# A change to a kernel

A Trainium2 kernel in Tile. Each change is traced through the code before it is run; then its result is given, and at the end why.

## The inputs

From the reference program:

~~~python
D_MODEL = 2048
BATCH = 1
SEQ = 256
DEPTH = 1
A_HEADS = 8
A_EXPAND = 128
A_HEAD_V = 128
A_WIDTH = A_HEADS * A_EXPAND
A_CHUNK = 16
B_GROUPS = ((128, 1), (512, 4), (2048, 16))
B_HEADS_PER_GROUP = 4
B_HEADS = B_HEADS_PER_GROUP * len(B_GROUPS)
B_HEAD_DIM = 64
B_WIDTH = B_HEADS * B_HEAD_DIM
B_OUT = B_HEADS_PER_GROUP * B_HEAD_DIM
C_WIDTH = 768
C_KERNEL = 31
REL_BUCKETS = 32
REL_MAX_DIST = 2048
D_FF = 4 * D_MODEL
N_BRANCH = 3
IN_SPLITS = (A_WIDTH, A_WIDTH, A_HEADS * A_HEAD_V, A_HEADS * A_HEAD_V,
             B_WIDTH, B_WIDTH, B_WIDTH, C_WIDTH, C_WIDTH)
IN_WIDTH = sum(IN_SPLITS)
EPS = 1e-6
MASK_VALUE = -1e30
TINY = 1e-30
CTX_LEN = 256
GRID_W = 64
MIX_WIDTH = D_MODEL
MLSTM_HEAD_DIM = 128
MLSTM_HEADS = (MIX_WIDTH // 2) // MLSTM_HEAD_DIM
MLSTM_WIDTH = MLSTM_HEADS * MLSTM_HEAD_DIM
MLSTM_CHUNK = 128
DIFF_V_DIM = 128
DIFF_QK_DIM = DIFF_V_DIM // 2
DIFF_HEADS = (MIX_WIDTH - MLSTM_WIDTH) // DIFF_V_DIM
DIFF_WIDTH = DIFF_HEADS * DIFF_V_DIM
def setup_inputs(seed=0):
    out = dict(first_inputs(seed))
    for name, value in second_inputs(seed + 1).items():
        if name != "x":
            out[name + "_2"] = value
    return out
def setup_inputs(seed=0):
    import zlib
    import numpy as np
    out = dict(_drawn_inputs(seed))
    spreads = {}
    factors = {'rel_bias': 3.021,
     'mix_norm_pre': 4.448,
     'mix_norm_post': 5.625,
     'b_gate': 8.0,
     'hgrn_norm_w': 7.965,
     'conv_b': 8.0,
     'conv_ln_g': 7.338,
     'conv_ln_b': 43.084,
     'mlp_norm_pre': 5.333,
     'mlp_norm_post': 5.621,
     'g_pre_mix_2': 4.424,
     'g_post_mix_2': 4.104,
     'conv_qk_b_2': 64.0,
     'g_mlstm_2': 6.732,
     'lambda_q1_2': 64.0,
     'lambda_k1_2': 64.0,
     'lambda_q2_2': 8.0,
     'lambda_k2_2': 8.0,
     'g_diff_2': 12.138,
     'g_pre_ffn_2': 3.035,
     'g_post_ffn_2': 4.204,
     'conv_ffn_b_2': 8.0}
    for name, (base, spread) in spreads.items():
        noise = np.random.default_rng([zlib.crc32(name.encode()), seed]).standard_normal(out[name].shape)
        drawn = base * np.exp(spread * noise) if base else spread * noise
        out[name] = __import__('jax').numpy.asarray(drawn.astype(out[name].dtype))
    for name, factor in factors.items():
        out[name] = (out[name] * factor).astype(out[name].dtype)
    return out
~~~

## The kernel

This version passes the check below. Parts that the changes do not touch are left out, as marked.

~~~python
import math
from collections import deque
from contextlib import ExitStack
import numpy as np
import concourse.bacc as _bacc
import concourse.bass as bass
import concourse.tile as tile
from concourse import mybir
from concourse.bass_utils import run_bass_kernel_spmd as _run
from concourse._compat import with_exitstack
F32 = mybir.dt.float32
F32R = mybir.dt.float32r
I32 = mybir.dt.int32
AF = mybir.ActivationFunctionType
ALU = mybir.AluOpType
AX = mybir.AxisListType
PSUM = bass.MemoryType.PSUM
DRAM = bass.MemoryType.DRAM
P = 128
D = 2048
KD = D // P
T = 256
EPS = 1e-6
TINY = 1e-30
NEG = -1e30
FIRST = 10_000_000
N_S, N_X = 57, 12
RATES = (0.4, 0.4, 0.7, 0.2)
A_HEADS, A_W = 8, 1024
B_GROUPS = ((128, 1), (512, 4), (2048, 16))
B_SLOTS, B_HD, B_W = 4, 64, 768
C_W, C_K = 768, 31
REL_BUCKETS, REL_MAX_DIST = 32, 2048
OFF_AQ, OFF_AF, OFF_AI, OFF_AG = 0, 1024, 2048, 3072
OFF_BQ, OFF_BV, OFF_CA, OFF_CG = 4096, 5632, 6400, 7168
D_FF = 8192
M_HEADS, M_HD, M_W = 8, 128, 1024
OFF_MQ, OFF_MK, OFF_MV, OFF_MO, OFF_MG = 0, 1024, 2048, 3072, 4096
OFF_DQ, OFF_DK, OFF_DV = 4128, 5152, 6176
D_HEADS, D_QK, D_V = 8, 64, 128
GRID_W, ROPE_BASE = 64, 10000.0
D_FF_2 = 5632
LAM_INIT = 0.8 - 0.6 * math.exp(0.0)
HG_LEVELS = (1, 2, 4, 8, 16, 32)
def _constants():
    i = np.arange(P)
    ident = np.eye(P, dtype=np.float32)
    anti = np.ascontiguousarray(ident[::-1])
    upper = (i[:, None] <= i[None, :]).astype(np.float32)
    rot = np.zeros((P, P), np.float32)
    for p in range(P):
        if (p % 32) < 16:
            rot[p + 16, p] = -1.0
        else:
            rot[p - 16, p] = 1.0
    cst = np.concatenate([ident, anti, upper, rot], axis=1)
    parts = []
    for m in HG_LEVELS:
        tq = np.array([b * 2 * m + m + e for b in range(64 // m) for e in range(m)])
        same = (i[:, None] // (2 * m)) == (tq[None, :] // (2 * m))
        parts.append((same & ((i[:, None] % (2 * m)) < m)).astype(np.float32))
    hmask = np.concatenate(parts, axis=1)
    row = np.repeat(np.arange(T // GRID_W, dtype=np.float32), GRID_W)
    col = np.tile(np.arange(GRID_W, dtype=np.float32), T // GRID_W)
    nf = D_QK // 4
    inv = (np.float32(ROPE_BASE) ** (-np.arange(nf, dtype=np.float32) / np.float32(nf))).astype(np.float32)
    ang = np.stack([row[:, None] * inv, col[:, None] * inv], axis=1)
    ang = np.stack([ang, ang], axis=2).reshape(T, D_QK).astype(np.float32)
    trig = np.concatenate([np.tile(np.cos(ang).T, (2, 1)), np.tile(np.sin(ang).T, (2, 1))], axis=1)
    d = np.arange(512) - 256
    dist = np.maximum(d, 0)
    exact = REL_BUCKETS // 2
    with np.errstate(divide="ignore"):
        lg = np.log(np.maximum(dist, 1).astype(np.float32) / np.float32(exact)) / np.float32(
            math.log(REL_MAX_DIST / exact)) * np.float32(REL_BUCKETS - exact)
    large = exact + lg.astype(np.int32)
    bucket = np.where(dist < exact, dist, np.clip(large, exact, REL_BUCKETS - 1))
    onehot = np.zeros((REL_BUCKETS + 1, 3, 512), np.float32)
    for g, (window, dil) in enumerate(B_GROUPS):
        ok = (d >= 0) & (d % dil == 0) & (d // dil <= window // dil)
        for e in range(512):
            onehot[bucket[e] if ok[e] else REL_BUCKETS, g, 511 - e] = 1.0
    i, j = i[:, None], i[None, :]
    tri = np.concatenate([i >= j, i > j, i < j], axis=1).astype(np.float32)
    return {"k_cst": cst, "k_trig": trig.astype(np.float32), "k_tri": tri, "k_hmask": hmask,
            "k_onehot": onehot.reshape(REL_BUCKETS + 1, 3 * 512)}
class _Net:
    def __init__(self, ctx, tc, I):
        self.tc, self.nc, self.I = tc, tc.nc, I
        pool = lambda name, **kw: ctx.enter_context(tc.tile_pool(name=name, bufs=1, **kw))
        self.const = pool("const")
        self.wp = pool("wp")
        self.dp = pool("dp")
        self.ps = pool("ps", space=PSUM)
        self.dr = pool("dr", space=DRAM)
        self.n = 0
        self.marks = []
        self.bg = deque()
        self.rate, self.count = 0.0, 0.0
    def nm(self, s):
        self.n += 1
        return f"{s}{self.n}"
    def mark(self, label):
        self.marks.append((self.n, label))
    def load(self, dst, src):
        self.tc.keep_in_program_order(self.nc.sync.dma_start(dst, src))
    def keep(self, shape, name, dt=F32):
        return self.const.tile(shape, dt, tag=name, name=name)
    def S(self, name, shape=(P, 2, T), dt=F32):
        return self.dp.tile(list(shape), dt, tag="S", bufs=N_S, name=self.nm(name))
    def S_list(self, name, n, shape=(P, 2, T), dt=F32):
        return [self.S(name, shape, dt) for _ in range(n)]
    def X(self, name, shape=(P, 2, T), dt=F32):
        return self.dp.tile(list(shape), dt, tag="X", bufs=N_X, name=self.nm(name))
    def small(self, name, shape, bufs=12):
        return self.dp.tile(list(shape), F32, tag="sm", bufs=bufs, name=self.nm(name))
    def mp(self, name, shape=(P, 512), dt=F32):
        return self.ps.tile(list(shape), dt, tag="mp", bufs=4, name=self.nm(name))
    def acc(self, name, shape=(P, 2, T)):
        return self.ps.tile(list(shape), F32, tag="acc", bufs=4, name=self.nm(name))
    def split(self, hi, lo, x):
        self.nc.scalar.activation(hi, x, AF.Copy)
        self.nc.vector.tensor_tensor(lo, x, hi, op=ALU.subtract)
    def tick(self):
        self.count += self.rate
        while self.bg and self.count >= 1.0:
            self.count -= 1.0
            self.bg.popleft()[1]()
        if not self.bg:
            self.count = 0.0
    def need(self, label):
        while any(l == label for l, _ in self.bg):
            self.bg.popleft()[1]()
    def weights(self, w, r0, c0, ncol, nk=2):
        tc, nc = self.tc, self.nc
        with tc.high_priority(offset=FIRST):
            raw = self.wp.tile([P, nk, ncol], F32, tag="raw", bufs=5, name=self.nm("raw"))
            wh = self.wp.tile([P, nk, ncol], F32R, tag="wh", bufs=3, name=self.nm("wh"))
            wl = self.wp.tile([P, nk, ncol], F32R, tag="wl", bufs=3, name=self.nm("wl"))
            nc.sync.dma_start(raw, w[r0:r0 + nk * P, c0:c0 + ncol].rearrange("(k p) n -> p k n", p=P))
            self.split(wh, wl, raw)
        self.tick()
        return wh, wl
    @staticmethod
    def at(x, k):
        return x[k // 2][:, k % 2, :] if isinstance(x, (list, tuple)) else x[:, k, :]
    def col_product(self, w, r0, c0, ncol, acts, evac, nk=KD):
        self.col_products([(w, r0, c0, ncol, evac)], acts, range(nk // 2))
    def col_products(self, jobs, acts, order=range(KD // 2)):
        nc = self.nc
        banks = {}
        order = list(order)
        for u in order:
            for j, (w, r0, c0, ncol, evac) in enumerate(jobs):
                nm = ncol // P
                wh, wl = self.weights(w, r0 + u * 2 * P, c0, ncol)
                for a, (xh, xl) in enumerate(acts):
                    for b in range((nm + 1) // 2):
                        if u == order[0]:
                            banks[j, a, b] = self.acc("ca")
                        ms = range(2 * b, min(2 * b + 2, nm))
                        for kk in range(2):
                            k = 2 * u + kk
                            for m in ms:
                                po = banks[j, a, b][:, m % 2, :]
                                cs = slice(m * P, m * P + P)
                                first = u == order[0] and kk == 0 and m == ms[0]
                                last = u == order[-1] and kk == 1 and m == ms[-1]
                                nc.tensor.matmul(po, wh[:, kk, cs], self.at(xh, k), start=first, stop=False)
                                nc.tensor.matmul(po, wh[:, kk, cs], self.at(xl, k), start=False, stop=False)
                                nc.tensor.matmul(po, wl[:, kk, cs], self.at(xh, k), start=False, stop=last)
        for (j, a, b), ps in banks.items():
            with self.tc.high_priority(offset=FIRST // 2):
                jobs[j][4](a, b, ps)
    def row_product(self, w, r0, c0, ncol, acts, evac, order=range(KD // 2)):
        nc = self.nc
        order = list(order)
        banks = [[self.acc("ra", (P, ncol)) for _ in range(2)] for _ in acts]
        for u in order:
            wh, wl = self.weights(w, r0 + u * 2 * P, c0, ncol)
            for a, (xh, xl) in enumerate(acts):
                for t in range(2):
                    ts = slice(t * P, t * P + P)
                    for kk in range(2):
                        k = 2 * u + kk
                        po = banks[a][t]
                        first, last = u == order[0] and kk == 0, u == order[-1] and kk == 1
                        h, l = self.at(xh, k)[:, ts], self.at(xl, k)[:, ts]
                        nc.tensor.matmul(po, h, wh[:, kk, :], start=first, stop=False)
                        nc.tensor.matmul(po, h, wl[:, kk, :], start=False, stop=False)
                        nc.tensor.matmul(po, l, wh[:, kk, :], start=False, stop=last)
        for a in range(len(acts)):
            for t in range(2):
                with self.tc.high_priority(offset=FIRST // 2):
                    evac(a, t, banks[a][t])
    def setup(self):
        nc, I = self.nc, self.I
        cst = self.keep([P, 4 * P], "cst")
        nc.sync.dma_start(cst, I["k_cst"])
        self.ident, self.anti, self.upper, self.rot = (cst[:, i * P:(i + 1) * P] for i in range(4))
        self.ones = self.keep([P, P], "ones")
        nc.vector.memset(self.ones, 1.0)
        self.eps = self.keep([P, 1], "eps")
        nc.vector.memset(self.eps, EPS)
# ... lines 205 to 213 left out
        ps = self.mp("pk", (P, P))
# ... lines 215 to 222 left out
    def rows(v):
        return v.rearrange("o (r c) -> (o r) c", c=P)
    def ada_block(self, w, c0, cs, finish, now):
        nc = self.nc
        accs = []
        def unit(u):
            def go():
                if u == 0:
                    for _ in cs:
                        accs.append(self.wp.tile([P, 512], F32, tag="aa", bufs=2, name=self.nm("aa")))
# ... lines 233 to 237 left out
                else:
                    tl = self.wp.tile([P, 2, 512], F32, tag="ar", bufs=2, name=self.nm("ar"))
# ... lines 240 to 252 left out
    def queue(self, label, units, now=False):
        for u in units:
            if now:
                u()
            else:
                self.bg.append((label, u))
# ... lines 259 to 276 left out
    def ada_rows(self, label, w, part, bias, post, c):
# ... lines 278 to 291 left out
        return out
    def spread(self, cols, n, name):
        nc = self.nc
        ps = self.mp(name, (P, n * P))
        for j in range(n):
            dg = self.X("dg", (P, P))
            nc.vector.tensor_scalar(dg, self.ident, cols[:, j:j + 1], None, op0=ALU.mult)
            nc.tensor.matmul(ps[:, j * P:(j + 1) * P], self.ones, dg, start=True, stop=True)
        return ps
# ... lines 301 to 303 left out
        ps = self.mp("ss", (P, n))
# ... lines 305 to 308 left out
        nc.scalar.activation(sd, ps, AF.Sqrt, bias=self.eps, scale=1.0 / count)
# ... lines 310 to 312 left out
    def rstd_rows(self, ss, count):
        nc = self.nc
        r = self.small("rr", (P, 1))
        nc.vector.tensor_reduce(r, ss, axis=AX.X, op=ALU.add)
        nc.scalar.activation(r, r, AF.Sqrt, bias=self.eps, scale=1.0 / count)
        nc.vector.reciprocal(r, r)
        return r
    def load_rows(self, src):
        x = [[self.S("x", (P, 512)) for _ in range(4)] for _ in range(2)]
        for t in range(2):
            for n in range(4):
                self.load(x[t][n], src[t * P:(t + 1) * P, n * 512:(n + 1) * 512])
        return x
    def store_rows(self, dst, x):
        for t in range(2):
            for n in range(4):
                self.nc.sync.dma_start(dst[t * P:(t + 1) * P, n * 512:(n + 1) * 512], x[t][n])
    def squares(self, x):
        ss = [self.small("ss", (P, 4)) for _ in range(2)]
        for t in range(2):
            for n in range(4):
                self.square_sum(x[t][n], ss[t][:, n:n + 1])
        return ss
    def square_sum(self, x, out):
        junk = self.X("sq", (P, 512))
        self.nc.scalar.activation(junk, x, AF.Square, accum_out=out)
# ... lines 339 to 374 left out
    def project(self, w, act, order, gw):
        nc = self.nc
        y = [[None] * 4 for _ in range(2)]
        ss = [self.small("ys", (P, 4)) for _ in range(2)]
        for n in range(4):
            def evac(a, t, ps):
                self.square_sum(ps, ss[t][:, n:n + 1])
                y[t][n] = self.S("y", (P, 512))
                nc.vector.tensor_tensor(y[t][n], ps, gw[n], op=ALU.mult)
            self.row_product(w, 0, n * 512, 512, [act], evac, order)
        return y, ss
    def down(self, w, g, G, u, y, ss, gw):
        nc = self.nc
        for n in range(4):
# ... lines 389 to 397 left out
            self.row_product(w, g * 1024, n * 512, 512, [u], evac, range(len(u[0])))
    def conv_columns(self, act):
        nc = self.nc
        w = self.I["w_in"][0]
        sg, u = [None] * 3, [None] * 3
        def gate(b0):
            def evac(a, b, ps):
                sg[b0 + b] = self.S("sg")
                nc.scalar.activation(sg[b0 + b], ps, AF.Sigmoid)
            return evac
        def glu(b0):
            def evac(a, b, ps):
                u[b0 + b] = self.S("u")
                nc.vector.tensor_tensor(u[b0 + b], ps, sg[b0 + b], op=ALU.mult)
            return evac
        self.col_products([(w, 0, OFF_CG, 512, gate(0)), (w, 0, OFF_CA, 512, glu(0))], [act])
        self.col_product(w, 0, OFF_CG + 512, 256, [act], gate(2))
        self.col_product(w, 0, OFF_CA + 512, 256, [act], glu(2))
        return u
    def conv_mix(self, u):
        nc = self.nc
        KC = C_W // P
        y = [self.S("cy") for _ in range(3)]
        for j in range(C_K):
            tap = C_K - 1 if j == 0 else j - 1
            s = C_K - 1 - tap
            for ct in range(KC):
                ui, yi = u[ct // 2][:, ct % 2, :], y[ct // 2][:, ct % 2, :]
                wc = self.conv_w[tap][:, ct:ct + 1]
                if j == 0:
                    nc.vector.tensor_scalar(yi, ui, wc, self.conv_b[:, ct:ct + 1], op0=ALU.mult, op1=ALU.add)
                else:
                    nc.vector.scalar_tensor_tensor(yi[:, s:], ui[:, :T - s], wc, yi[:, s:], op0=ALU.mult, op1=ALU.add)
        def total(tiles, scale, func, bias):
            ps = self.mp("cs", (P, 2))
            for t in range(2):
                for ct in range(KC):
                    nc.tensor.matmul(ps[:, t:t + 1], tiles[ct // 2][:, ct % 2, t * P:(t + 1) * P],
                                     self.ones[:, 0:1], start=(ct == 0), stop=(ct == KC - 1))
            c = self.small("cc", (P, 2))
            nc.scalar.activation(c, ps, func, bias=bias, scale=scale)
            return c
        mean = self.spread(total(y, 1.0 / C_W, AF.Copy, 0.0), 2, "cm")
        sq = []
        for i in range(3):
            for e in range(2):
                nc.vector.tensor_tensor(y[i][:, e, :], y[i][:, e, :], mean, op=ALU.subtract)
            q = self.X("cq")
            nc.scalar.activation(q, y[i], AF.Square)
            sq.append(q)
        sd = total(sq, 1.0 / C_W, AF.Sqrt, self.eps)
        rs = self.small("crs", (P, 2))
        nc.vector.reciprocal(rs, sd)
        R = self.spread(rs, 2, "cR")
        yc = self.S_list("yc", 3, dt=F32R), self.S_list("yc", 3, dt=F32R)
        for ct in range(KC):
            z = self.X("cz", (P, T))
            nc.vector.tensor_tensor(z, y[ct // 2][:, ct % 2, :], R, op=ALU.mult)
            nc.scalar.activation(z, z, AF.Silu, bias=self.ln_b[:, ct:ct + 1], scale=self.ln_g[:, ct:ct + 1])
            self.split(self.at(yc[0], ct), self.at(yc[1], ct), z)
        return yc
    def attn_bias(self):
        nc, I = self.nc, self.I
        H = 3 * B_SLOTS
        oh = self.X("oh", (REL_BUCKETS + 1, 512))
        tab = self.keep([REL_BUCKETS + 1, H], "tab")
        nc.vector.memset(tab, NEG)
        nc.sync.dma_start(tab[:REL_BUCKETS, :], I["rel_bias"])
        self.bias_dram = self.dr.tile([H, 512], F32, name="bias_dram")
        for g in range(3):
            if g:
                oh = self.X("oh", (REL_BUCKETS + 1, 512))
            self.load(oh, I["k_onehot"][:, g * 512:(g + 1) * 512])
            ps = self.mp("bt", (P, 512))
            nc.tensor.matmul(ps[:B_SLOTS, :], tab[:, g * B_SLOTS:(g + 1) * B_SLOTS], oh, start=True, stop=True)
            sb = self.X("bt", (B_SLOTS, 512))
            nc.scalar.activation(sb, ps[:B_SLOTS, :], AF.Copy)
            nc.sync.dma_start(self.bias_dram[g * B_SLOTS:(g + 1) * B_SLOTS, :], sb)
    def attn_columns(self, act):
        nc = self.nc
        w = self.I["w_in"][0]
        qk = [None] * 6
        v = {}
        def put(c):
            def evac(a, b, ps):
                i = 2 * c + b
                qk[i] = self.S("qk")
                nc.scalar.activation(qk[i], ps, AF.Copy, scale=B_HD ** -0.5 if i < 3 else 1.0)
            return evac
        def put_v(c, ncol):
            def evac(a, t, ps):
                v[c, t] = self.S("av", (P, ncol))
                nc.scalar.activation(v[c, t], ps, AF.Copy)
            return evac
        for c in range(3):
            self.col_product(w, 0, OFF_BQ + c * 512, 512, [act], put(c))
        self.row_product(w, 0, OFF_BV, 512, [act], put_v(0, 512))
        self.row_product(w, 0, OFF_BV + 512, 256, [act], put_v(1, 256))
        return qk, v
    def attn_mix(self, qk, v):
        nc = self.nc
        yb = self.S_list("yb", 1, dt=F32R), self.S_list("yb", 1, dt=F32R)
        po = None
        for j in range(B_SLOTS):
            bias = self.X("bi0", (P, 2, T)), self.X("bi1", (P, 1, T))
            for g in range(3):
                h = g * B_SLOTS + j
                src = self.bias_dram[h:h + 1, :]
                self.load(bias[g // 2][:, g % 2, :],
                          bass.AP(tensor=src.tensor, offset=src.offset, ap=[[1, P], [1, T]]))
            if j % 2 == 0:
                po = self.mp("ao", (P, T))
            pr = slice((j % 2) * 64, (j % 2) * 64 + 64)
            for t in range(2):
                n = (t + 1) * P
                ps = [self.mp("as", (P, 2, n)), self.mp("as", (P, 1, n))]
                lg = [self.X("al", (P, 2, n)), self.X("al", (P, 1, n))]
                mx = self.small("am", (P, 2))
                for i in range(2):
                    for g in range(2 * i, min(2 * i + 2, 3)):
                        h = g * B_SLOTS + j
                        hp = slice((h % 2) * 64, (h % 2) * 64 + 64)
                        q, k = qk[h // 4], qk[3 + h // 4]
                        e = (h // 2) % 2
                        nc.tensor.matmul(ps[i][:, g % 2, :], q[hp, e, t * P:(t + 1) * P], k[hp, e, :n],
                                         start=True, stop=False)
                        nc.tensor.matmul(ps[i][:, g % 2, :], self.anti, bias[i][:, g % 2, T - n:],
                                         start=False, stop=True)
                    nc.vector.tensor_reduce(mx[:, i:i + 1], ps[i], axis=AX.XY, op=ALU.max)
                nm = self.small("an", (P, 1))
                nc.vector.tensor_tensor(nm, mx[:, 0:1], mx[:, 1:2], op=ALU.max)
                nc.vector.tensor_scalar(nm, nm, -1.0, None, op0=ALU.mult)
                z = self.small("az", (P, 2))
                for i in range(2):
                    nc.scalar.activation(lg[i], ps[i], AF.Exp, bias=nm, accum_out=z[:, i:i + 1])
                r = self.small("ar", (P, 1))
                nc.vector.tensor_tensor(r, z[:, 0:1], z[:, 1:2], op=ALU.add)
                nc.vector.reciprocal(r, r)
                for i in range(2):
                    nc.vector.tensor_scalar(lg[i], lg[i], r, None, op0=ALU.mult)
                blocks = [(g, s) for g in range(3) for s in range(t + 1)]
                for c in range(0, len(blocks), 4):
                    grp = blocks[c:c + 4]
                    pt = self.mp("at", (P, 4, P))
                    for i, (g, s) in enumerate(grp):
                        nc.tensor.transpose(pt[:, i, :], lg[g // 2][:, g % 2, s * P:(s + 1) * P], self.ident)
                    st = self.X("ap", (P, 4, P))
                    nc.scalar.activation(st[:, :len(grp), :], pt[:, :len(grp), :], AF.Copy)
                    for i, (g, s) in enumerate(grp):
                        h = g * B_SLOTS + j
                        vt = v[0, s][:, h * 64:h * 64 + 64] if h < 8 else v[1, s][:, (h - 8) * 64:(h - 7) * 64]
                        nc.tensor.matmul(po[pr, t * P:(t + 1) * P], vt, st[:, i, :],
                                         start=(c == 0 and i == 0), stop=(c + i == len(blocks) - 1))
            if j % 2 == 1:
                z = self.X("ab", (P, T))
                nc.scalar.activation(z, po, AF.Copy)
                self.split(self.at(yb[0], j // 2), self.at(yb[1], j // 2), z)
        return yb
    def hgrn_bounds(self, logits):
        nc = self.nc
        n = A_W // P
        k = lambda s: self.keep([P, n], s)
        one, lb, om, la, l1, du = k("hg1"), k("hglb"), k("hgom"), k("hgla"), k("hgl1"), k("hgdu")
        nc.vector.tensor_tensor(one, logits, logits, op=ALU.subtract)
        nc.scalar.activation(one, one, AF.Exp)
        nc.vector.reciprocal(lb, one)
        nc.vector.tensor_tensor(one, one, lb, op=ALU.mult)
        nc.vector.tensor_tensor(lb, one, one, op=ALU.subtract)
        nc.vector.tensor_scalar(lb, lb, 0.0, None, op0=ALU.max)
        nc.vector.tensor_scalar(om, lb, -1.0, 1.0, op0=ALU.mult, op1=ALU.add)
        nc.vector.tensor_scalar(la, lb, TINY, float(2.0 ** 60), op0=ALU.add, op1=ALU.mult)
        nc.scalar.activation(la, la, AF.Ln)
        nc.vector.tensor_scalar(la, la, -60.0 * math.log(2.0), None, op0=ALU.add)
        nc.scalar.activation(l1, om, AF.Ln)
        nc.vector.tensor_tensor(du, l1, la, op=ALU.subtract)
        self.hg = dict(om=om, la=la, l1=l1, du=du)
    def hgrn_columns(self, act, grp):
        nc = self.nc
        w = self.I["w_in"][0]
        q, f, og, v = [None] * 2, [None] * 2, [None] * 2, [None] * 2
        def put(dst, func):
            def evac(a, b, ps):
                dst[b] = self.S("hq")
                nc.scalar.activation(dst[b], ps, func)
            return evac
        c = grp * 512
        self.col_product(w, 0, OFF_AF + c, 512, [act], put(f, AF.Copy))
        self.col_product(w, 0, OFF_AQ + c, 512, [act], put(q, AF.Silu))
        def put_v(a, t, ps):
            v[t] = self.S("hv", (P, 512))
            nc.scalar.activation(v[t], ps, AF.Copy)
        self.row_product(w, 0, OFF_AI + c, 512, [act], put_v)
        self.col_product(w, 0, OFF_AG + c, 512, [act], put(og, AF.Silu))
        return q, f, og, v
    def hgrn_pair(self, cols, grp, pr, ya):
        nc = self.nc
        q, z, og, v = cols[0][pr], cols[1][pr], cols[2][pr], cols[3]
        h0 = 4 * grp + 2 * pr
        hg = self.hg
        X = self.X
        t0, t1, Pt, k = X("h0"), X("h1"), X("hP"), X("hk")
        nc.vector.scalar_tensor_tensor(t0, z, -1.0, z, op0=ALU.mult, op1=ALU.max)
        nc.scalar.activation(t0, t0, AF.Exp, scale=-1.0)
        nc.scalar.activation(t0, t0, AF.Ln, bias=1.0)
        nc.vector.scalar_tensor_tensor(t1, z, 0.0, t0, op0=ALU.min, op1=ALU.subtract)
        nc.vector.tensor_tensor(k, t1, z, op=ALU.subtract)
        nc.scalar.activation(k, k, AF.Exp)
        for e in range(2):
            c = slice(h0 + e, h0 + e + 1)
            nc.vector.tensor_scalar(k[:, e, :], k[:, e, :], hg["om"][:, c], None, op0=ALU.mult)
            nc.vector.tensor_scalar(Pt[:, e, :], t1[:, e, :], hg["l1"][:, c], hg["la"][:, c], op0=ALU.add, op1=ALU.max)
            nc.vector.tensor_scalar(t1[:, e, :], t1[:, e, :], hg["du"][:, c], None, op0=ALU.add)
        nc.vector.scalar_tensor_tensor(t0, t1, -1.0, t1, op0=ALU.mult, op1=ALU.max)
        nc.scalar.activation(t0, t0, AF.Exp, scale=-1.0)
        nc.scalar.activation(t0, t0, AF.Ln, bias=1.0)
        nc.vector.tensor_tensor(Pt, Pt, t0, op=ALU.add)
        AT, Xs = X("hA"), X("hX")
        Kb = [X("hK"), X("hK")]
        ps = self.mp("hd", (P, 2, 2, P))
        for e in range(2):
            for t in range(2):
                ts = slice(t * P, t * P + P)
                nc.tensor.matmul(ps[:, e, t, :], k[:, e, ts], q[:, e, ts], start=True, stop=True)
        A4 = AT.rearrange("p h (t c) -> p (h t) c", t=2)
        nc.vector.tensor_tensor(A4, ps.rearrange("p h t c -> p (h t) c"),
                                self.ident.unsqueeze(1).broadcast_to([P, 4, P]), op=ALU.mult)
        nc.vector.memset(Xs, 0.0)
        for b in Kb:
            nc.scalar.activation(b, k, AF.Copy)
        ax = None
        for li, m in enumerate((1, 2, 4, 8, 16, 32, 64, 128)):
            nb = T // (2 * m)
            v4 = lambda x: x.rearrange("p h (b two m) -> p (h b) two m", two=2, m=m)
            q4, k4, P4, X4 = v4(q), v4(k), v4(Pt), v4(Xs)
            K = Kb[li % 2]
            eq = X("he", (P, 2, 2 * nb, m))
            nc.scalar.activation(eq[:, 0], P4[:, :, 1, :], AF.Exp)
            Q = X("hQ", (P, 2 * nb, m))
            nc.vector.tensor_tensor(Q, q4[:, :, 1, :], eq[:, 0], op=ALU.mult)
            if m == 1:
                pass
            else:
                nc.scalar.activation(eq[:, 1], X4[:, :, 0, :], AF.Exp)
                nc.vector.tensor_tensor(v4(K)[:, :, 0, :], k4[:, :, 0, :], eq[:, 1], op=ALU.mult)
            if m < 128:
                tB = P4[:, :, 1, m - 1:m].broadcast_to([P, 2 * nb, m])
                nc.vector.tensor_tensor(X4[:, :, 0, :], X4[:, :, 0, :], tB, op=ALU.add)
                tA = P4[:, :, 0, m - 1:m].broadcast_to([P, 2 * nb, m])
                nc.vector.tensor_tensor(P4[:, :, 1, :], P4[:, :, 1, :], tA, op=ALU.add)
            Qf = Q.rearrange("p b m -> p (b m)")
            ps = self.mp("hl", (P, 4, 64))
            if m < 128:
                for e in range(2):
                    for t in range(2):
                        i = 2 * e + t
                        nc.tensor.matmul(ps[:, i, :], K[:, e, t * P:(t + 1) * P], Qf[:, i * 64:i * 64 + 64],
                                         start=True, stop=True)
            if m < 64:
                for i in range(4):
                    o = A4[:, i, :].rearrange("p (b two m) -> p b two m", two=2, m=m)[:, :, 1, :]
                    mk = self.hmask[li].bitcast(I32).rearrange("p (b m) -> p b m", m=m)
                    nc.vector.copy_predicated(o, mk, ps[:, i, :].rearrange("p (b m) -> p b m", m=m))
            elif m == 64:
                nc.scalar.activation(A4[0:64, :, 64:128], ps[0:64], AF.Copy)
            else:
                pc = ps.rearrange("p a c -> p (a c)")
                for e in range(2):
                    nc.tensor.matmul(pc[:, e * P:(e + 1) * P], K[:, e, 0:P], Qf[:, e * P:(e + 1) * P],
                                     start=True, stop=True)
                ax = X("hx", (P, 2, P))
                nc.scalar.activation(ax, pc, AF.Copy)
        ps = self.mp("ho", (P, 2, T))
        for e in range(2):
            vs = slice((2 * pr + e) * P, (2 * pr + e + 1) * P)
            nc.tensor.matmul(ps[:, e, 0:P], v[0][:, vs], AT[:, e, 0:P], start=True, stop=True)
            nc.tensor.matmul(ps[:, e, P:T], v[0][:, vs], ax[:, e, :], start=True, stop=False)
            nc.tensor.matmul(ps[:, e, P:T], v[1][:, vs], AT[:, e, P:T], start=False, stop=True)
        sq = X("hs")
        nc.scalar.activation(sq, ps, AF.Square)
        o = X("hn")
        nc.scalar.activation(o, ps, AF.Identity, scale=self.hg_norm[:, 0:1])
        rc = self.rstd_cols([[sq[:, e, t * P:(t + 1) * P]] for e in range(2) for t in range(2)], P)
        R = self.spread(rc, 4, "hR")
        nc.vector.tensor_tensor(o, o, og, op=ALU.mult)
        nc.vector.tensor_tensor(o, o, R.rearrange("p (h t) -> p h t", h=2), op=ALU.mult)
        for y in ya:
            y.append(self.S("ya", dt=F32R))
        self.split(ya[0][-1], ya[1][-1], o)
    def branch(self, br, w_out, nk, act, yact, merged, last=None):
        nc = self.nc
        for n in range(4):
            sg = [None, None]
            def gate(a, b, ps):
                sg[b] = self.S("gt")
                for e in range(2):
                    k = br * KD + 4 * n + 2 * b + e
                    nc.scalar.activation(sg[b][:, e, :], ps[:, e, :], AF.Sigmoid, bias=self.b_gate[:, k:k + 1])
            def out(a, b, ps):
                i = 2 * n + b
                if merged[i] is None:
                    merged[i] = self.S("mg")
                    nc.vector.tensor_tensor(merged[i], ps, sg[b], op=ALU.mult)
                    return
                nc.vector.tensor_tensor(sg[b], ps, sg[b], op=ALU.mult)
                nc.vector.tensor_tensor(merged[i], merged[i], sg[b], op=ALU.add)
                if last is not None:
                    for m in last:
                        m.append(self.S("mh", dt=F32R))
                    self.split(last[0][i], last[1][i], merged[i])
            self.col_product(self.I["w_gate"][0], 0, br * D + n * 512, 512, [act], gate)
            self.col_product(w_out, 0, n * 512, 512, [yact], out, nk=nk)
    def first_block(self):
        nc, I, rows = self.nc, self.I, self.rows
        self.setup()
        x = self.load_rows(I["x"][0])
        c1, c2, cx = self.pack("p_c", [rows(I["c"]), rows(I["c_2"]), I["c_ctx_2"].rearrange("(r c) -> r c", c=P)])
        pc = self.keep([P, 3 * KD], "p_ca")
        for i, c in enumerate((c1, c2, cx)):
            nc.scalar.activation(pc[:, i * KD:(i + 1) * KD], c, AF.Silu)
        self.c1, self.c2, self.cx = (pc[:, i * KD:(i + 1) * KD] for i in range(3))
        b_ada, = self.pack("p_ba", [rows(I["b_ada"])])
        pre, self.b_gate, pre2 = self.pack("p_1", [rows(I[k]) for k in ("mix_norm_pre", "b_gate", "mlp_norm_pre")])
        k16 = lambda n: self.keep([P, KD], n)
        ss = self.squares(x)
        A1, sh1, A2, sh2 = k16("A1"), k16("sh1"), k16("A2"), k16("sh2")
        w_ada = I["w_ada"][0]
        self.ada_cols("a", w_ada, b_ada, pre, [self.c1], (0, [(A1, sh1)]), now=True)
        self.ada_cols("b", w_ada, b_ada, pre2, [self.c1], (3, [(A2, sh2)]))
        gw1 = self.ada_rows("b", w_ada, 2, I["b_ada"], I["mix_norm_post"], self.c1)
        act = self.pre_norm(x, ss, A1, sh1)
        cw = I["conv_w"].rearrange("o j (r c) -> (o j r) c", c=P)
        n = 20 * 6
        tap = self.pack("p_cw0", [cw[:n]])[0], self.pack("p_cw1", [cw[n:]])[0]
        self.conv_w = [tap[j // 20][:, (j % 20) * 6:(j % 20) * 6 + 6] for j in range(C_K)]
        self.conv_b, self.ln_g, self.ln_b, lb, self.hg_norm = self.pack("p_cb", [
            rows(I[k]) for k in ("conv_b", "conv_ln_g", "conv_ln_b", "hgrn_lb_logits", "hgrn_norm_w")])
        self.attn_bias()
        self.hgrn_bounds(lb)
        self.rate = RATES[0]
        self.mark("conv cols")
        u = self.conv_columns(act)
        self.mark("conv mix")
        yc = self.conv_mix(u)
        self.mark("attn cols")
        qk, v = self.attn_columns(act)
        self.mark("attn mix")
        yb = self.attn_mix(qk, v)
        hm = self.S("hmask", (P, 64 * len(HG_LEVELS)))
        self.load(hm, I["k_hmask"])
        self.hmask = [hm[:, 64 * i:64 * i + 64] for i in range(len(HG_LEVELS))]
        ya = [], []
        for g in range(2):
            self.mark(f"hgrn cols{g}")
            cols = self.hgrn_columns(act, g)
            self.mark(f"hgrn mix{g}")
            for pr in range(2):
                self.hgrn_pair(cols, g, pr, ya)
        merged = [None] * 8
        self.mark("gate c")
        self.branch(2, I["w_c_out"][0], 6, act, yc, merged)
        self.second_prepare()
        self.mark("gate b")
        self.branch(1, I["w_b_out"][0], 2, act, yb, merged)
        mg = [], []
        self.mark("gate a")
        self.branch(0, I["w_a_out"][0], 8, act, ya, merged, mg)
        self.need("b")
        self.mark("w_o")
        gw2 = self.ada_rows("c", w_ada, 5, I["b_ada"], I["mlp_norm_post"], self.c1)
        self.second_queue()
        x = self.load_rows(I["x"][0])
        y, ss = self.project(I["w_o"][0], mg, range(KD // 2), gw1)
        return x, self.post_norm(y, ss, x), A2, sh2, gw2
    def first_ffn(self, x, ss, A2, sh2, gw2, before_last):
        nc, I = self.nc, self.I
        self.mark("ffn1")
        self.rate = RATES[1]
        act = self.pre_norm(x, ss, A2, sh2)
        y = [[None] * 4 for _ in range(2)]
        ss = [self.small("ys", (P, 4)) for _ in range(2)]
        G = D_FF // 1024
        def up(g):
            uh, ul = [None] * 4, [None] * 4
            for c in range(2):
                def evac(a, b, ps):
                    r = self.X("re")
                    nc.scalar.activation(r, ps, AF.Relu)
                    nc.scalar.activation(r, r, AF.Square)
                    i = 2 * c + b
                    uh[i], ul[i] = self.S("uh", dt=F32R), self.S("ul", dt=F32R)
                    self.split(uh[i], ul[i], r)
                self.col_product(I["w_up"][0], 0, g * 1024 + c * 512, 512, [act], evac)
            return uh, ul
        us = up(0)
        for g in range(G):
            nxt = up(g + 1) if g + 1 < G else None
            if g == G - 1:
                self.need("c")
                before_last()
            self.down(I["w_down"][0], g, G, us, y, ss, gw2)
            us = nxt
        return x, self.post_norm(y, ss, x)
    def diff_lambda(self):
        nc, I = self.nc, self.I
        v = self.X("lv", (P, 4, D_QK))
        for i, n in enumerate(("lambda_q1_2", "lambda_k1_2", "lambda_q2_2", "lambda_k2_2")):
            self.load(v[:, i, :], I[n].broadcast_to([P, D_QK]))
        pr = self.X("lp", (P, 2, D_QK))
        nc.vector.tensor_tensor(pr[:, 0, :], v[:, 0, :], v[:, 1, :], op=ALU.mult)
        nc.vector.tensor_tensor(pr[:, 1, :], v[:, 2, :], v[:, 3, :], op=ALU.mult)
        e = self.small("le", (P, 2))
        nc.vector.tensor_reduce(e, pr, axis=AX.X, op=ALU.add)
        nc.scalar.activation(e, e, AF.Exp)
        self.lam = self.keep([P, 1], "lam")
        nc.vector.tensor_tensor(self.lam, e[:, 0:1], e[:, 1:2], op=ALU.subtract)
        nc.vector.tensor_scalar(self.lam, self.lam, LAM_INIT, None, op0=ALU.add)
    def diff_columns(self, lat, cx, grp):
        nc = self.nc
        w = self.I["w_in_2"][0]
        q, k, v = [None] * 2, [[None] * 2, [None] * 2], [[None] * 2, [None] * 2]
        cos = self.trig[:, 0:T].unsqueeze(1).broadcast_to([P, 2, T])
        sin = self.trig[:, T:2 * T].unsqueeze(1).broadcast_to([P, 2, T])
        def rope(ps, scale):
            o = self.S("dq")
            nc.scalar.activation(o, ps, AF.Copy, scale=scale)
            rt = self.mp("rt", (P, 2, T))
            nc.tensor.matmul(rt.rearrange("p e t -> p (e t)"), self.rot, o.rearrange("p e t -> p (e t)"),
                             start=True, stop=True)
            t = self.X("rp")
            nc.vector.tensor_tensor(t, rt, sin, op=ALU.mult)
            nc.vector.tensor_tensor(o, o, cos, op=ALU.mult)
            nc.vector.tensor_tensor(o, o, t, op=ALU.add)
            return o
        def put_q(a, b, ps):
            q[b] = rope(ps, D_QK ** -0.5)
        def put_k(a, b, ps):
            if a == 0:
                k[1][b] = rope(ps, 1.0)
            else:
                k[0][b] = self.S("dk")
                nc.scalar.activation(k[0][b], ps, AF.Copy)
        def put_v(a, t, ps):
            v[1 - a][t] = self.S("dv", (P, 512))
            nc.scalar.activation(v[1 - a][t], ps, AF.Copy)
        c = grp * 512
        self.col_product(w, 0, OFF_DQ + c, 512, [lat], put_q)
        self.col_product(w, 0, OFF_DK + c, 512, [lat, cx], put_k)
        self.row_product(w, 0, OFF_DV + c, 512, [lat, cx], put_v)
        return q, k, v
    def diff_pair(self, cols, grp, pr, dout):
        nc = self.nc
        q, k, v = cols
        po = self.mp("do", (P, 2, T))
        for e in range(2):
            vs = slice((2 * pr + e) * P, (2 * pr + e + 1) * P)
            for t in range(2):
                ts = slice(t * P, t * P + P)
                p, z = [None, None], self.small("dz", (P, 2))
                for c in range(2):
                    cp = slice(c * D_QK, (c + 1) * D_QK)
                    ps = self.mp("ds", (P, 2, T))
                    for i in range(2):
                        nc.tensor.matmul(ps[:, i, :], q[pr][cp, e, ts], k[i][pr][cp, e, :], start=True, stop=True)
                    nm = self.small("dm", (P, 1))
                    nc.vector.tensor_reduce(nm, ps, axis=AX.XY, op=ALU.max, negate=True)
                    p[c] = self.X("dp")
                    nc.scalar.activation(p[c], ps, AF.Exp, bias=nm, accum_out=z[:, c:c + 1])
                nc.vector.reciprocal(z, z)
                nc.vector.tensor_tensor(z[:, 1:2], z[:, 1:2], self.lam, op=ALU.mult)
                nc.vector.tensor_scalar(p[1], p[1], z[:, 1:2], None, op0=ALU.mult)
                nc.vector.scalar_tensor_tensor(p[0].rearrange("p a b -> p (a b)"), p[0].rearrange("p a b -> p (a b)"),
                                               z[:, 0:1], p[1].rearrange("p a b -> p (a b)"),
                                               op0=ALU.mult, op1=ALU.subtract)
                pt = self.mp("dt", (P, 4, P))
                for i in range(4):
                    nc.tensor.transpose(pt[:, i, :], p[0][:, i // 2, (i % 2) * P:(i % 2 + 1) * P], self.ident)
                st = self.X("dT", (P, 4, P))
                nc.scalar.activation(st, pt, AF.Copy)
                for i in range(4):
                    nc.tensor.matmul(po[:, e, ts], v[i // 2][i % 2][:, vs], st[:, i, :], start=(i == 0), stop=(i == 3))
        sq, o = self.X("dsq"), self.X("dn")
        nc.scalar.activation(sq, po, AF.Square)
        nc.scalar.activation(o, po, AF.Identity, scale=self.g_diff[:, 0:1])
        rc = self.rstd_cols([[sq[:, e, t * P:(t + 1) * P]] for e in range(2) for t in range(2)], P)
        R = self.spread(rc, 4, "dR")
        nc.vector.tensor_tensor(o, o, R.rearrange("p (h t) -> p h t", h=2), op=ALU.mult)
        for d in dout:
            d.append(self.S("dout", dt=F32R))
        self.split(dout[0][-1], dout[1][-1], o)
    def conv3(self, out, ps, w, b, c):
        nc = self.nc
        cc = slice(c, c + 1)
        nc.scalar.activation(out, ps, AF.Identity, bias=b[:, cc], scale=w[1][:, cc])
        nc.vector.scalar_tensor_tensor(out[:, 1:], ps[:, :T - 1], w[0][:, cc], out[:, 1:], op0=ALU.mult, op1=ALU.add)
        nc.vector.scalar_tensor_tensor(out[:, :T - 1], ps[:, 1:], w[2][:, cc], out[:, :T - 1],
                                       op0=ALU.mult, op1=ALU.add)
    def mlstm_gates(self, lat, cx):
        nc, I = self.nc, self.I
        H = M_HEADS
        bg = self.X("mb", (P, 4 * H))
        self.load(bg, I["b_gate_2"].rearrange("o a b -> o (a b)").broadcast_to([P, 4 * H]))
        Ig, Lf = self.keep([P, 4, 2 * H], "mI"), self.keep([P, 4, 2 * H], "mL")
        tri = self.X("tri", (P, 3 * P))
        self.load(tri, I["k_tri"])
        lower, slower, supper = (tri[:, i * P:(i + 1) * P] for i in range(3))
        wh, wl = self.weights(I["w_in_2"][0], 0, OFF_MG, 4 * H, KD)
        gp = self.mp("mgp", (P, 4, 4 * H))
        for i in range(4):
            xh, xl = (lat, cx)[i // 2]
            ts = slice((i % 2) * P, (i % 2) * P + P)
            for k in range(KD):
                h, l = self.at(xh, k)[:, ts], self.at(xl, k)[:, ts]
                nc.tensor.matmul(gp[:, i, :], h, wh[:, k, :], start=(k == 0), stop=False)
                nc.tensor.matmul(gp[:, i, :], h, wl[:, k, :], start=False, stop=False)
                nc.tensor.matmul(gp[:, i, :], l, wh[:, k, :], start=False, stop=(k == KD - 1))
        g = self.X("mg", (P, 4, 4, H))
        nc.vector.tensor_tensor(g.rearrange("p i a b -> p i (a b)"), gp, bg.unsqueeze(1).broadcast_to([P, 4, 4 * H]),
                                op=ALU.add)
        e = self.small("mf", (P, 4, H))
        for d in range(2):
            ds = slice(d * H, d * H + H)
            nc.vector.tensor_copy(Ig[:, :, ds], g[:, :, 2 * d, :])
            f = g[:, :, 2 * d + 1, :]
            nc.vector.scalar_tensor_tensor(e, f, -1.0, f, op0=ALU.mult, op1=ALU.max)
            nc.scalar.activation(e, e, AF.Exp, scale=-1.0)
            nc.scalar.activation(e, e, AF.Ln, bias=1.0)
            nc.vector.scalar_tensor_tensor(Lf[:, :, ds], f, 0.0, e, op0=ALU.min, op1=ALU.subtract)
        ps = self.mp("mF", (P, 4, 2 * H))
        f, b = slice(0, H), slice(H, 2 * H)
        plan = {(0, f): ((self.upper, 0),), (1, f): ((self.ones, 0), (self.upper, 1)),
                (1, b): ((lower, 1),), (0, b): ((self.ones, 1), (lower, 0)),
                (3, f): ((slower, 3),), (2, f): ((self.ones, 3), (slower, 2)),
                (2, b): ((supper, 2),), (3, b): ((self.ones, 2), (supper, 3))}
        for (i, d), terms in plan.items():
            for j, (m, src) in enumerate(terms):
                nc.tensor.matmul(ps[:, i, d], m, Lf[:, src, d], start=(j == 0), stop=(j == len(terms) - 1))
        self.mA = A = self.keep([P, 4, 2 * H], "mA")
        F = self.keep([P, 2, 2 * H], "mF")
# ... lines 936 to 938 left out
        M = self.X("mM", (H, 2, T))
# ... lines 940 to 957 left out
        ps = self.mp("mc", (P, 2, 2 * H))
# ... lines 959 to 966 left out
        ps = self.mp("mn", (P, 2, H))
# ... lines 968 to 972 left out
        ps = self.mp("mw", (H, T))
# ... lines 974 to 982 left out
    def mlstm_columns(self, lat, cx, grp):
        nc = self.nc
        w = self.I["w_in_2"][0]
        q, k, v, og = [None] * 2, [[None] * 2, [None] * 2], [[None] * 2, [None] * 2], [None] * 2
        def conv(ps, c):
            o = self.S("mq")
            for e in range(2):
                self.conv3(o[:, e, :], ps[:, e, :], self.qk_w, self.qk_b, c + e)
            nc.scalar.activation(o, o, AF.Silu)
            return o
        def put_q(a, b, ps):
            q[b] = conv(ps, 4 * grp + 2 * b)
        def put_k(a, b, ps):
            k[a][b] = conv(ps, 8 + 4 * grp + 2 * b)
        def put_v(a, t, ps):
            v[a][t] = self.S("mv", (P, 4, M_HD + 1))
            nc.scalar.activation(v[a][t][:, :, :M_HD], ps.rearrange("p (h e) -> p h e", h=4), AF.Copy)
            nc.vector.memset(v[a][t][:, :, M_HD:], 1.0)
        def put_o(a, b, ps):
            og[b] = self.S("mo")
            nc.scalar.activation(og[b], ps, AF.Sigmoid)
# ... lines 1004 to 1009 left out
    def mlstm_head(self, cols, grp, hi, mout):
        nc = self.nc
        q, k, v, og = cols
        H, h = M_HEADS, 4 * grp + hi
        b, e = hi // 2, hi % 2
# ... lines 1015 to 1025 left out
        for d in range(2):
            j = d * H + h
            A = lambda i: self.mA[:, i, j:j + 1]
# ... lines 1029 to 1077 left out
    def second_prepare(self):
        nc, I, rows = self.nc, self.I, self.rows
        self.b_mod, = self.pack("p_bm", [rows(I["b_mod_2"])])
        self.pre_mix, self.pre_ffn, self.qk_b = self.pack("p_2", [
            rows(I[k]) for k in ("g_pre_mix_2", "g_pre_ffn_2", "conv_qk_b_2")])
        qkw, gm, gd = self.pack("p_3", [I["conv_qk_w_2"].rearrange("o j (r c) -> (o j r) c", c=P),
                                        rows(I["g_mlstm_2"]), rows(I["g_diff_2"])])
        self.qk_w = [qkw[:, i * KD:(i + 1) * KD] for i in range(3)]
        self.g_mlstm = gm
        self.g_diff = self.keep([P, 1], "gdiff")
        nc.vector.tensor_scalar(self.g_diff, gd, 1.0 - LAM_INIT, None, op0=ALU.mult)
        cw = I["conv_ffn_w_2"].rearrange("o j (r c) -> o j r c", c=P)
        self.ff_w = [self.pack(f"p_f{j}", [cw[0, j]])[0] for j in range(3)]
        self.ff_b, = self.pack("p_fb", [rows(I["conv_ffn_b_2"])])
        self.diff_lambda()
    def second_queue(self):
        I, w = self.I, self.I["w_mod_2"][0]
        k16 = lambda n: self.keep([P, KD], n)
        v = self.v2 = {n: k16("v2" + n) for n in ("A1", "sh1", "cA", "csh", "A2", "sh2")}
        self.ada_cols("d", w, self.b_mod, self.pre_mix, [self.c2, self.cx],
                      (0, [(v["A1"], v["sh1"]), (v["cA"], v["csh"])]))
        v["gw1"] = self.ada_rows("e", w, 2, I["b_mod_2"], I["g_post_mix_2"], self.c2)
        self.ada_cols("e", w, self.b_mod, self.pre_ffn, [self.c2], (3, [(v["A2"], v["sh2"])]))
        v["gw2"] = self.ada_rows("f", w, 5, I["b_mod_2"], I["g_post_ffn_2"], self.c2)
    def context(self):
        self.need("d")
        x = self.load_rows(self.I["ctx_2"][0])
        self.cx_act = self.pre_norm(x, self.squares(x), self.v2["cA"], self.v2["csh"])
    def second_mix(self, x, xs):
        nc, I, v2 = self.nc, self.I, self.v2
        self.mark("second")
        lat = self.pre_norm(x, xs, v2["A1"], v2["sh1"])
        x_dram = self.dr.tile([T, D], F32, name="x_dram")
# ... lines 1111 to 1114 left out
        dout, mout = ([], []), ([], [])
        self.mark("diff cols")
        self.rate = RATES[2]
        cols = self.diff_columns(lat, cx, 0)
        for g in range(2):
            if g:
                cols = self.diff_columns(lat, cx, 1)
            self.mark("diff mix")
            for pr in range(2):
                self.diff_pair(cols, g, pr, dout)
            if g == 0:
                self.mark("mgates")
                self.mlstm_gates(lat, cx)
        for g in range(2):
            self.mark("mlstm cols")
            cols = self.mlstm_columns(lat, cx, g)
            self.mark("mlstm mix")
            for hi in range(4):
                if hi % 2 == 0:
                    for m in mout:
                        m.append(self.S("mout", dt=F32R))
                self.mlstm_head(cols, g, hi, mout)
        self.need("e")
        self.mark("w_out2")
        act = mout[0] + dout[0], mout[1] + dout[1]
        x = self.load_rows(x_dram)
        y, ss = self.project(I["w_out_2"][0], act, (4, 5, 6, 7, 0, 1, 2, 3), v2["gw1"])
        return x, self.post_norm(y, ss, x)
    def second_ffn(self, x, xs, out):
        nc, I, v2 = self.nc, self.I, self.v2
        self.mark("ffn2")
        self.rate = RATES[3]
        act = self.pre_norm(x, xs, v2["A2"], v2["sh2"])
# ... lines 1148 to 1150 left out
        KF = D_FF_2 // P
        def up(c):
            g, uh, ul = [None] * 2, [None] * 2, [None] * 2
            def gate(a, b, ps):
                g[b] = self.X("fg")
                for e in range(2):
                    self.conv3(g[b][:, e, :], ps[:, e, :], self.ff_w, self.ff_b, 4 * c + 2 * b + e)
                nc.scalar.activation(g[b], g[b], AF.Silu)
            def val(a, b, ps):
                t = self.X("fv")
                for e in range(2):
                    self.conv3(t[:, e, :], ps[:, e, :], self.ff_w, self.ff_b, KF + 4 * c + 2 * b + e)
                nc.vector.tensor_tensor(t, t, g[b], op=ALU.mult)
                uh[b], ul[b] = self.S("uh", dt=F32R), self.S("ul", dt=F32R)
                self.split(uh[b], ul[b], t)
# ... lines 1166 to 1168 left out
        def ups(g):
            r = [up(c) for c in range(2 * g, min(2 * g + 2, D_FF_2 // 512))]
            return [t for u in r for t in u[0]], [t for u in r for t in u[1]]
        G = (D_FF_2 // 512 + 1) // 2
# ... lines 1173 to 1181 left out
def tile_two_blocks(ctx: ExitStack, tc: tile.TileContext, ins: dict, out: bass.AP):
    net = _Net(ctx, tc, ins)
    r = net.first_block()
    x, xs = net.first_ffn(*r, before_last=net.context)
    x, xs = net.second_mix(x, xs)
    net.second_ffn(x, xs, out)
_INS = ["x", "c", "rel_bias", "hgrn_lb_logits", "w_ada", "b_ada", "mix_norm_pre", "mix_norm_post", "w_in", "w_gate",
# ... lines 1189 to 1193 left out
def kernel(**inputs):
# ... lines 1195 to 1198 left out
    aps = {n: nc.dram_tensor(n, a.shape, mybir.dt.from_np(a.dtype), kind="ExternalInput").ap()
# ... lines 1200 to 1202 left out
    out = nc.dram_tensor("out", (T, D), F32, kind="ExternalOutput").ap()
# ... lines 1204 to 1208 left out
~~~

## The check

Each version is built for the chip and then run in the instruction-level simulator with its race detector on. The run must end, and the outputs must be finite and agree with the reference within bounds. A version can fail by a data race, a semaphore race, a deadlock, NaN or inf, wrong values, a read of memory that it has not written, or a refusal by the build. The simulator fills memory that was never written with NaN and refuses most reads of bytes that still belong to an earlier tile. Tile gives a tile its slot at its first write; tiles of one tag take their slots in the order in which the code first writes them, while other ready work may be reordered; a deadlock over slots is found when the kernel is built.

## Change 1, to the kernel above

~~~diff
--- before.py
+++ after.py
@@ -24,7 +24,7 @@
 TINY = 1e-30
 NEG = -1e30
 FIRST = 10_000_000
-N_S, N_X = 57, 12
+N_S, N_X = 50, 12
 RATES = (0.4, 0.4, 0.7, 0.2)
 A_HEADS, A_W = 8, 1024
 B_GROUPS = ((128, 1), (512, 4), (2048, 16))
~~~

### Trace

1. The diff has one hunk. `N_S, N_X = 57, 12` becomes `N_S, N_X = 50, 12`. It sets `bufs=N_S` for tag "S" in pool dp, through `S()` and `S_list()`. N_X, PSUM tags, shapes and indices keep their values.

2. Slot size. Most S tiles are (P, 2, T) or (P, 512) fp32, 2048 bytes per partition; "mv" is (P, 4, 129), 2064 bytes. The pool shrinks by about 14 KiB, so space is no concern. The question is whether more than 50 S tiles must ever be held together.

3. What holds normalised activations? `pre_norm` is left out. Its result is indexed by `self.at(xh, k)` for k up to 15, in a hi and a lo part, which is 16 blocks of T fp32 columns each: 16 tiles of 2 KiB. Could they live outside S? The passing version holds S 57 × 2080 = 118,560 bytes (2064 padded to a multiple of 32), X 24,576, raw 5 × 4096 = 20,480, wh and wl 24,576, aa 4096, ar 8192: 200,480 bytes. The Trainium skill's SBUF page gives about 208 KiB usable, 212,992 bytes, so about 12 KiB remains before const and "sm". A 32 KiB activation fits only in S; X has 12 slots. So each activation pair costs 16 S slots.

4. First block, conv to hgrn. The activation takes 16, `yc` 6, `yb` 2, `hm` 1, `cols` 8, `ya` up to 8: 41. Four `gw1` tiles, if they are in S (`ada_rows` is partly left out), make 45. This closes under 50.

5. Branches. In `self.branch(2, ...)`: 16 + 6 + 2 + 8 + `merged` 8 + `sg` 2 = 42, or 46 with gw1. In the last branch at n=2, 16 + 8 + 2 + 12 `mh` + 2 = 40, or 44. The projection `w_o` holds mg 16, x 8, y 8, plus possible gw tiles 8: 40. All fit.

6. First ffn, middle trip g=1. `nxt = up(g + 1) if g + 1 < G else None` runs while `us` is still unread by `self.down`. Live: x 8 (needed by `post_norm(y, ss, x)`), act 16, y 8 (written in the left-out part of `down`, likely S), us 8, nxt 8: 48. Four gw2 tiles in S would make 52. The placement of gw2 is unseen, so this is only a suspicion; 48 alone fits. On the last trip act is dead, and the context load replaces it.

7. Diff phase. `lat` 16 and `cx` 16 are both live. `diff_columns` adds q 2, k 4, v 4: 42. `dout` adds two per pair: on g=1, pr=0 this is 42 + 4 + 2 = 48. At pr=1 the reads of q, k and v precede the `split` into dout, so those slots can return. The phase fits on the printed lines.

8. Mlstm, g=0. `lat` and `cx` are needed again by `mlstm_columns(lat, cx, g)` at g=1, so 32 slots stay held. `dout` has 2 groups × 2 pairs × 2 parts = 8 tiles, read only in `act = mout[0] + dout[0], mout[1] + dout[1]`: 40 held. The g=0 columns write q 2 ("mq"), k 4, v 4 ("mv"), og 2 ("mo"): 12, reaching 52. Then `m.append(self.S("mout", dt=F32R))` adds two for heads 0 and 1, reaching 54 while v and most columns are still wanted by heads 2 and 3. With 57 slots 54 fits; with 50 it does not.

9. Can early releases save it? All 12 column tiles are read by `mlstm_head` calls after `mlstm_columns` returns: q, k and og block b by heads 2b and 2b+1, v by every head. The head body is partly left out, but head 2 needs block 1 of q, k and og, and all of v. The first head cannot finish without its own q, k, v and og, and its `mout` tiles come after all twelve in the tag's order: the 51st first write falls inside g=0's columns.

10. Can g=1 run ahead and free `lat`? Its products use "acc" with `bufs=4`, and each evacuation writes an S tile. Those first writes come after the stalled g=0 tile in the tag's order. The later products therefore wait for banks, and the last readers of lat and cx wait behind them. `dout` is released only by the output projection, later still. The cycle is closed.

11. Finding: the 51st S tile waits on lat, cx and dout, whose last readers depend on that tile. This is certain from the printed lines given step 3; the ffn may meet it earlier if gw2 lies in S. Bytes stay in order through slot waits, so no race or stale read comes first. Forecast: the build finds a deadlock over slots.

Verdict before the run: it deadlocks (chance of passing: 3 in 100).

### Result

The version deadlocked.

~~~text
DeadlockException: Deadlock detected!
Tile wh3660_22691 (needed by I-22694, InstActivation from kernel.py::122) is waiting for a slot of tag 'wh' of pool 'wp' (bufs=3); all of that tag's slots are held by wh3648_22592, wh3653_22627, wh3657_22661.
Tile mq3642_22579 (needed by I-22580, InstActivation from kernel.py::890) is waiting for a slot of tag 'S' of pool 'dp' (bufs=50); all of that tag's slots are held by dout3275_20001, dout3276_20002, dout3324_20153, dout3325_20154, dout3518_21647, dout3519_21648, dout3567_21799, dout3568_21800, gw2863_17856, gw3008_18438, gw3133_19017, gw3204_19655, hh2935_18172, hh2939_18184, hh2945_18200, hh2949_18212, hh2955_18228, hh2959_18240, hh2965_18256, hh2969_18268, hh3065_18692, hh3069_18704, hh3075_18720, hh3079_18732, hh3085_18748, hh3089_18760, hh3095_18776, hh3099_18788, hl2936_18173, hl2940_1818 [cut]
Tile raw3682_22868 (needed by I-22871, InstDMACopy from kernel.py::140) is waiting for a slot of tag 'raw' of pool 'wp' (bufs=5); all of that tag's slots are held by raw3659_22690, raw3663_22724, raw3667_22758, raw3670_22788, raw3674_22822.
Tile ra3646_22590 (needed by I-22620, InstMatmult from kernel.py::189) is waiting for a slot of tag 'acc' of pool 'ps' (bufs=4); all of that tag's slots are held by ca3611_22138, ra3643_22587, ra3644_22588, ra3645_22589.
Tile ar3890_24427 (needed by I-24428, InstDMACopy from kernel.py::240) is waiting for a slot of tag 'ar' of pool 'wp' (bufs=2); all of that tag's slots are held by ar3879_24329, ar3886_24393.
Tile aa3878_24328 (needed by I-24331, InstTensorScalarPtr from kernel.py::246) is waiting for a slot of tag 'aa' of pool 'wp' (bufs=2); all of that tag's slots are held by aa3699_22981, aa3821_23710.
If the tiles on a line above must be live at the same time, raise bufs= for their tag or give some of them another tag.
  line 1204, in kernel: with tile.TileContext(nc, schedule_with_timeline_sim=True) as tc:
~~~

## Trying a fix

Steps 8 to 11 found this fault: `mq3642_22579` waits for tag 'S' (bufs=50) while `dout`, `gw`, `hh` and `hl` tiles hold slots; the list is cut. `N_S` 50 set it off. A repair must free seven slots; dout, idle until `act`, gives eight through DRAM, without SBUF cost.

~~~diff
--- before.py
+++ after.py
@@ -882,7 +882,6 @@
         R = self.spread(rc, 4, "dR")
         nc.vector.tensor_tensor(o, o, R.rearrange("p (h t) -> p h t", h=2), op=ALU.mult)
-        for d in dout:
-            d.append(self.S("dout", dt=F32R))
-        self.split(dout[0][-1], dout[1][-1], o)
+        i = 2 * grp + pr
+        nc.sync.dma_start(dout[i * P:(i + 1) * P, :], o.rearrange("p e t -> p (e t)"))
     def conv3(self, out, ps, w, b, c):
         nc = self.nc
@@ -1114,4 +1113,5 @@
         self.load(self.trig, I["k_trig"])
         dout, mout = ([], []), ([], [])
+        d_dram = self.dr.tile([4 * P, 2 * T], F32, name="d_dram")
         self.mark("diff cols")
         self.rate = RATES[2]
@@ -1122,5 +1122,5 @@
             self.mark("diff mix")
             for pr in range(2):
-                self.diff_pair(cols, g, pr, dout)
+                self.diff_pair(cols, g, pr, d_dram)
             if g == 0:
                 self.mark("mgates")
@@ -1137,4 +1137,10 @@
         self.need("e")
         self.mark("w_out2")
+        for i in range(4):
+            o = self.X("dl")
+            self.load(o.rearrange("p e t -> p (e t)"), d_dram[i * P:(i + 1) * P, :])
+            for d in dout:
+                d.append(self.S("dout", dt=F32R))
+            self.split(dout[0][-1], dout[1][-1], o)
         act = mout[0] + dout[0], mout[1] + dout[1]
         x = self.load_rows(x_dram)
~~~

The mlstm phase needs eight S slots fewer while the tag lost seven, so it is no tighter than in the passing version. The reload comes after the last readers of lat and cx, when dout fits again. Values are unchanged, and Tile orders the DRAM write before the read. The risk is the second ffn: x, act, y, us, nxt and likely gw make 52, as likely in the first ffn, which got past 50 with two tiles waiting. Chance of passing: 80 in 100.

The patched version passed the check.

The run confirms that spilling `dout` lets the build finish with 50 slots, and that the second ffn fits; nothing ran on a chip. The patch cures the fault and keeps `N_S` at 50, giving up residency in SBUF for four DRAM stores and loads. "A repair must free seven slots" is false: seven is the cut in `bufs`, not a shown minimum. The forecast's `gw` in the ffn totals is inferred: the message lists `gw` tiles under tag 'S', but the lines that make them are left out. A count between 50 and 57 was not tried.

## Why change 1 failed

The rule comes from the message: a tile waits while every slot of its tag is held, and the build deadlocks when each holder's last reader itself waits behind that tile. With four `gw` tiles the count before the g=0 columns is at least 8 + 4 + 32 = 44, and the twelve columns make at least 56. The cut list and the left-out lines may hide a further tile. That is over 50, while the passing version shows that 57 slots are enough.

On a chip. The build stops while the instructions are being ordered, so no program exists and nothing reaches a chip.

The trace in hindsight. The forecast was right. Steps 8 to 10 decided it: long-lived tiles plus the first mlstm columns exceed 50.

Step 7's "42 + 4 + 2 = 48" is false: it leaves out four `gw` tiles and counts one q and two k tiles already dead at the `dout` write. On the printed lines and the four `gw` tiles that moment holds 42 + 4 + 4 + 2 - 3 = 49.

Step 8's "40 held" is false: with `gw` it is at least 44. Its "reaching 52" then becomes at least 56, and its "reaching 54" becomes at least 58, which the passing 57 slots could not hold at once; the left-out head lines decide that overlap.

The result settles step 4's doubt whether gw tiles use S. It also answers steps 6 and 11: the build got past the first ffn. Step 3 leaned on left-out lines and held.

Step 9's place for the stall held. Since at least 44 + 12 = 56 is over 50, the finding stands. In the patched version `dout` leaves that count: at least 36 held, and at least 48 with the twelve columns.

To carry over. When a change cuts `bufs` of a shared tag, count at each phase every tile whose last reader comes later, including rows prepared early such as `gw`, and add the phase's own tiles before comparing with the new count. A total above the count is a deadlock only if no holder can be released without the waiting tile; otherwise the tile just waits.
